# A change to a kernel

A Trainium2 kernel in raw Bass for eight cores. Each change is traced through the code before it is run; then its result is given, and at the end why.

## The inputs

From the reference program:

~~~python
D_MODEL = 1024
BATCH = 2
SEQ = 8192
DEPTH = 1
GRID_W = 64
CTX_LEN = 256
HEAD_DIM = 64
N_Q_HEADS = 8
N_KV_HEADS = 2
GQA_GROUP = N_Q_HEADS // N_KV_HEADS
WINDOW = 128
BLOCK = 128
ROPE_BASE = 10000.0
ROPE_PAIRS = HEAD_DIM // 4
N_GMLP_GROUPS = 8
GMLP_GROUP_DIM = 64
GMLP_WIDTH = N_GMLP_GROUPS * GMLP_GROUP_DIM
CHUNK = 128
FFN_HIDDEN = ((8 * D_MODEL // 3 + 255) // 256) * 256
Q_W = N_Q_HEADS * HEAD_DIM
KV_W = N_KV_HEADS * HEAD_DIM
IN_SPLITS = (Q_W, Q_W + KV_W, Q_W + 2 * KV_W, Q_W + 2 * KV_W + GMLP_WIDTH,
             Q_W + 2 * KV_W + 2 * GMLP_WIDTH, Q_W + 2 * KV_W + 2 * GMLP_WIDTH + D_MODEL)
IN_W = Q_W + 2 * KV_W + 2 * GMLP_WIDTH + 2 * D_MODEL
LN_EPS = 1e-5
NEG_INF = -1e30
DEEPNORM_ALPHA = (2 * DEPTH) ** 0.25
DEEPNORM_BETA = (8 * DEPTH) ** -0.25
kernel_name = 'hybrid_window_gqa_gmlp_dit_block'
def setup_inputs(seed: int = 0) -> dict:
    key = jax.random.key(seed)
    ks = jax.random.split(key, 21)
    f32 = jnp.float32
    def nrm(k, shape, s):
        return jax.random.normal(k, shape, f32) * s
    return {
        'x': nrm(ks[0], (BATCH, SEQ, D_MODEL), 1.0),
        'c': nrm(ks[1], (BATCH, D_MODEL), 1.0),
        'ctx': nrm(ks[2], (BATCH, CTX_LEN, D_MODEL), 1.0),
        'c_ctx': nrm(ks[3], (D_MODEL,), 1.0),
        'w_ada': nrm(ks[4], (DEPTH, D_MODEL, 6 * D_MODEL), 0.5 * D_MODEL ** -0.5),
        'b_ada': nrm(ks[5], (DEPTH, 6 * D_MODEL), 0.02),
        'w_in': nrm(ks[6], (DEPTH, D_MODEL, IN_W), D_MODEL ** -0.5),
        'attn_sink': nrm(ks[7], (DEPTH, N_Q_HEADS), 0.5),
        'gmlp_ln_g': 1.0 + nrm(ks[8], (DEPTH, GMLP_WIDTH), 0.02),
        'gmlp_ln_b': nrm(ks[9], (DEPTH, GMLP_WIDTH), 0.02),
        'w_spatial': nrm(ks[10], (DEPTH, N_GMLP_GROUPS, CHUNK, CHUNK), CHUNK ** -0.5),
        'b_spatial': 1.0 + nrm(ks[11], (DEPTH, N_GMLP_GROUPS, CHUNK), 0.02),
        'w_branch_a': nrm(ks[12], (DEPTH, Q_W, D_MODEL), Q_W ** -0.5),
        'w_branch_b': nrm(ks[13], (DEPTH, GMLP_WIDTH, D_MODEL), GMLP_WIDTH ** -0.5),
        'w_out': nrm(ks[14], (DEPTH, D_MODEL, D_MODEL), DEEPNORM_BETA * D_MODEL ** -0.5),
        'ln1_g': 1.0 + nrm(ks[15], (DEPTH, D_MODEL), 0.02),
        'ln1_b': nrm(ks[16], (DEPTH, D_MODEL), 0.02),
        'w_ffn_in': nrm(ks[17], (DEPTH, D_MODEL, 2 * FFN_HIDDEN), D_MODEL ** -0.5),
        'w_ffn_out': nrm(ks[18], (DEPTH, FFN_HIDDEN, D_MODEL), DEEPNORM_BETA * FFN_HIDDEN ** -0.5),
        'ln2_g': 1.0 + nrm(ks[19], (DEPTH, D_MODEL), 0.02),
        'ln2_b': nrm(ks[20], (DEPTH, D_MODEL), 0.02),
    }
~~~

## The kernel

This version passes the check below. Parts that the changes do not touch are left out, as marked.

~~~python
import numpy as np
from contextlib import ExitStack
import concourse.bass as bass
import concourse.mybir as mybir
from concourse.bass_utils import run_bass_kernel_spmd
F32 = mybir.dt.float32
BF16 = mybir.dt.bfloat16
AF = mybir.ActivationFunctionType
ALU = mybir.AluOpType
NCORES = 8
D = 1024
T = 2048
NT = 16
TH = 2304
NTH = 18
CTX = 256
FFH = 2816
NF = 22
FG = 2
NR = NF // FG
ALPHA = 2.0 ** 0.25
EPS = 1e-5
SEQ = 8192
IN_SPLITS = (512, 640, 768, 1280, 1792, 2816, 3840)
DEBUG_STOP = None
class Sched:
    ENG = ('pe', 'act', 'dve', 'pool', 'sp')
    def __init__(self):
        self.q = {e: [] for e in self.ENG}
        self.cnt = {e: 0 for e in self.ENG}
        self.waited = {e: {} for e in self.ENG}
        self.dmacnt = {}
    def _resolve(self, eng, deps):
# ... lines 34 to 36 left out
        while stack:
            d = stack.pop()
            if d is None:
                continue
            if isinstance(d, tuple) and len(d) == 2 and isinstance(d[0], str):
# ... lines 42 to 49 left out
        return ws
    def op(self, eng, fn, deps=(), sig=True):
        ws = self._resolve(eng, deps)
        tick = None
        if sig:
            self.cnt[eng] += 1
            tick = (eng, self.cnt[eng])
        self.q[eng].append((ws, fn, eng if sig else None, 1))
        return tick
    def dma(self, eng, fn, key, deps=()):
        ws = self._resolve(eng, deps)
        self.dmacnt[key] = self.dmacnt.get(key, 0) + 16
        self.q[eng].append((ws, fn, 'dma:' + key, 16))
        return ('dma:' + key, self.dmacnt[key])
    def barrier(self):
        ticks = [(e, c) for e, c in self.cnt.items() if c > 0]
        ticks += [('dma:' + k, c) for k, c in self.dmacnt.items()]
        for e in self.ENG:
            ws = self._resolve(e, ticks)
            if ws:
                self.q[e].append((ws, None, None, 0))
    def emit(self, nc, es):
        sems = {}
        for e in self.ENG:
            sems[e] = es.enter_context(nc.semaphore("s_" + e))
        for k in self.dmacnt:
            sems['dma:' + k] = es.enter_context(nc.semaphore("d_" + k))
# ... lines 77 to 79 left out
        for e in self.ENG:
            items = self.q[e]
            def body(engine, items=items):
                for (ws, fn, sigkey, inc) in items:
                    for (p, t) in ws:
                        engine.wait_ge(sems[p], t)
                    if fn is None:
                        continue
                    ins = fn(engine)
                    if sigkey is not None:
                        ins.then_inc(sems[sigkey], inc)
            reg[e](body)
class Arena:
    def __init__(self, nc, es, nbytes):
        self.t = es.enter_context(nc.sbuf_tensor("arena", [128, nbytes // 2], BF16))
        self.nbytes = nbytes
        self.top = 0
        self.marks = {}
    def alloc(self, dtype, shape, at=None):
        esz = 4 if dtype == F32 else 2
        n = int(np.prod(shape))
        nb = (n * esz + 63) // 64 * 64
        if at is None:
            off = self.top
            self.top += nb
# ... lines 105 to 110 left out
        if len(shape) == 2:
            a = a.rearrange('p (a b) -> p a b', a=shape[0])
        elif len(shape) == 3:
            a = a.rearrange('p (a b c) -> p a b c', a=shape[0], b=shape[1])
        return a, off, nb
def run_pipeline(stages, n_items, hook=None):
    K = len(stages)
    for it in range(n_items + K - 1):
        for k in reversed(range(K)):
            i = it - k
            if 0 <= i < n_items:
                stages[k](i)
        if hook is not None:
            hook(it)
def build_nc(debug_stop=None):
    nc = bass.Bass("TRN2", target_bir_lowering=False)
    es = ExitStack()
    S = Sched()
    def din(name, shape):
        return nc.dram_tensor(name, list(shape), F32, kind="ExternalInput").ap()
# ... lines 131 to 157 left out
    out_d = nc.dram_tensor("out", [T, D], F32, kind="ExternalOutput").ap()
    xmid_d = nc.dram_tensor("xmid_d", [T, D], F32).ap()
    dbg = {}
    ARENA_BYTES = 212736
    A = Arena(nc, es, ARENA_BYTES)
    bank = es.enter_context(nc.psum_tensor("bank", [128, 8 * 512], F32))
    def bk(i):
        return bank[:, i * 512:(i + 1) * 512]
    def bk2(i):
        return bank[:, i * 512:(i + 2) * 512]
    def bkb(i):
        return bk(i).bitcast(BF16)
# ... lines 170 to 185 left out
    CONST_END = A.top
    RA = A.top
    hT, _, nbA = A.alloc(BF16, [8, TH])
    RB = A.top
    RB_SIZE = 64 * 1024
    A.top = RB + RB_SIZE
    RC = A.top
    RC_SIZE = 36 * 1024
    A.top = RC + RC_SIZE
    RD = A.top
    RD_SIZE = 32 * 1024
    A.top = RD + RD_SIZE
    RE = A.top
    RE_SIZE = ARENA_BYTES - RE
# ... lines 200 to 204 left out
    RK = o
# ... lines 206 to 209 left out
    RB_END = o
    assert RK == RB + 48 * 1024 and o <= RB + RB_SIZE, (o - RB)
    yaT, ybT, h2T = qT, guT, hT
    def sp_load(dst, src, key='const', deps=()):
        return S.dma('sp', lambda e, dst=dst, src=src: e.dma_start(out=dst, in_=src), key, deps)
    def pool_cast_load(dst, src, key, deps=()):
        return S.dma('pool', lambda e, dst=dst, src=src: e.dma_start(out=dst, in_=src, max_dma_last_dim=4096), key, deps)
    def flat(ap):
        return ap.rearrange('p a b -> p (a b)')
    def colpos(ti):
        return {0: 2048, NT + 1: 2176}.get(ti, (ti - 1) * 128)
# ... lines 221 to 235 left out
    RE_FREE = RE + 384 + nb
# ... lines 237 to 250 left out
    def x_load(g, i, deps=()):
        kindt, ti = groups[g][i]
        src = xh if kindt == 'x' else ctxb
        t_x[(g, i)] = S.dma('sp', lambda e, i=i, src=src, ti=ti: e.dma_start(out=xin[i], in_=src[ti * 128:(ti + 1) * 128, :]),
                            'xin%d' % i, deps=[xin_free[i], deps])
    for i in range(4):
        x_load(0, i)
    t_wada0 = {}
    for blk in (0, 2, 1, 3):
        t_wada0[blk] = pool_cast_load(flat(wring0[blk]), wada[blk], 'wada_e%d' % blk)
    t_m2 = S.op('pool', lambda e: e.memset(neghalf, -0.5))
    t_m3 = S.op('pool', lambda e: e.memset(epst, EPS))
# ... lines 263 to 265 left out
    t_rope = [None] * 5
    def rope_load(g, deps=()):
        n_ = 512 if g < 4 else 256
        sp_load(ropet[g % 2][:, 0, 0:n_], ropec_d[:, g * 512:g * 512 + n_], 'rope%d' % (g % 2), deps=[rope_free[g % 2], deps])
        t_rope[g] = sp_load(ropet[g % 2][:, 1, 0:n_], ropes_d[:, g * 512:g * 512 + n_], 'rope%d' % (g % 2))
    t_wqk, t_wu = [None] * 5, [None] * 4
    first = [('u', 0), ('u', 1), ('q', 0), ('u', 2), ('q', 1), ('u', 3), ('q', 2), ('q', 3), ('q', 4)]
    for kd, m in first:
# ... lines 274 to 277 left out
        if (kd, m) == ('q', 0):
            t_perm = pool_cast_load(perm, perm_d, 'perm')
    t_wvvb = pool_cast_load(flat(wvvb), wvvb_d, 'wvvb')
    T_CONST, t_gb = [t_m2], []
    def cb_load():
        for dst, src in ((flat(wst), wst_d), (glbb, glb_d), (flat(masks), masks_d)):
            T_CONST.append(pool_cast_load(dst, src, 'cb'))
    def sp_consts():
        t_gb.append(sp_load(g1bc, badabc_d[:, 0:1024], 'g1b'))
        t_gb.append(sp_load(g2bc, badabc_d[:, 1024:2048], 'g2b'))
        for dst, src in ((bsbc, bsbc_d), (esink, esink_d), (glgc, glgc_d)):
            T_CONST.append(sp_load(dst, src))
    rope_load(0, t_wada0[3])
    t_sc = S.op('act', lambda e: e.activation(out=sc, in_=cvec_f, func=AF.Silu), deps=[t_cvec])
    t_scb = S.op('pool', lambda e: e.tensor_copy(out=scb, in_=sc[:, 0:8].unsqueeze(2).to_broadcast([128, 8, 128])),
# ... lines 293 to 298 left out
    def mod_mm(blk, wb_, t_w, pm, t_bank):
        kind = colkind[blk]
        t_l = None
        for s in range(4):
            col = (kind * 8 + (blk % 2) * 4 + s) * 2
            for k in range(8):
                t_l = S.op('pe', lambda e, k=k, s=s, col=col, wb_=wb_, pm=pm: e.matmul(
                    pm[:, col:col + 2], lhsT=wb_[:, k, s * 128:(s + 1) * 128], rhs=sc[:, k:16:8],
                    start=(k == 0), stop=(k == 7)), deps=[t_w, t_sc, t_bank] if k == 0 else (),
                    sig=(k == 7 and s == 3))
        return t_l
    def mod_out(blk, pm, t_mm):
        kind = colkind[blk]
        lo = (kind * 8 + (blk % 2) * 4) * 2
        hi = lo + 8
        t0_ = S.op('dve', lambda e: e.tensor_tensor(out=modc[:, lo:hi], in0=pm[:, lo:hi], in1=badac[:, lo:hi], op=ALU.add),
                   deps=[t_mm, t_badac])
        if kind in (1, 3):
            t0_ = S.op('dve', lambda e: e.tensor_scalar(out=modc[:, lo:hi], in0=modc[:, lo:hi], scalar1=1.0,
                                                        scalar2=None, op0=ALU.add), deps=[t0_])
        return t0_
    def mcol(kind, chunk, which):
        return modc4[:, kind, chunk, which:which + 1]
    dq = {'blocks': [4, 5, 6, 7, 8, 9], 'issued': [], 'n_issued': 0, 'n_done': 0}
    ring1_free = [None, None]
    t_modc23 = []
    def p0_issue():
        if dq['n_issued'] >= len(dq['blocks']):
            return
        blk = dq['blocks'][dq['n_issued']]
        slot = dq['n_issued'] % 2
        dq['n_issued'] += 1
        t_w = pool_cast_load(flat(wring1[slot]), wada[blk], 'wada_d%d' % slot, deps=[ring1_free[slot]])
        dq['issued'].append((blk, slot, t_w))
    def p0_compute(bank):
        blk, slot, t_w = dq['issued'][dq['n_done']]
        dq['n_done'] += 1
        wb_ = wring1[slot]
        pb = bk(bank)
        if blk in colkind:
            ring1_free[slot] = t_mm = mod_mm(blk, wb_, t_w, pb, fb_free[bank])
            t_e = mod_out(blk, pb, t_mm)
            t_modc23.append(t_e)
        else:
            which, half = bcform[blk]
            for k in range(8):
                t_mm = S.op('pe', lambda e, k=k, pb=pb, wb_=wb_: e.matmul(
                    pb, lhsT=scb[:, k, :], rhs=wb_[:, k, :], start=(k == 0), stop=(k == 7)),
                    deps=[t_w, t_scb, fb_free[bank]] if k == 0 else (), sig=(k == 7))
            ring1_free[slot] = t_mm
            dst = (g1bc if which == 0 else g2bc)[:, half * 512:(half + 1) * 512]
            t_e = S.op('dve', lambda e, dst=dst, pb=pb: e.tensor_tensor(out=dst, in0=pb, in1=dst, op=ALU.add),
                       deps=[t_mm, t_gb[which]])
            t_g[(which, half)] = t_e
        fb_free[bank] = t_e
# ... lines 354 to 356 left out
    t_hT = [[None] * 8 for _ in groups]
    def ln_stats(g, i):
        st = stt[:, i]
        mv = mvr[:, i]
        S.op('dve', lambda e: e.bn_stats(out=st[:, 0:6], in_=xin[i][:, 0:512]), deps=[t_x[(g, i)], mv_free[i]], sig=False)
        t1 = S.op('dve', lambda e: e.bn_stats(out=st[:, 6:12], in_=xin[i][:, 512:1024]))
        ln[g]['ag'][i] = S.op('dve', lambda e: e.bn_aggr(out=mv[:, 0:2], in_=st[:, 0:12]), deps=[t1])
    def ln_rstd(g):
        t1 = S.op('pool', lambda e: e.tensor_scalar(out=mvr[:, 0:4, 4:5], in0=mvr[:, 0:4, 1:2], scalar1=EPS, scalar2=None,
                                                    op0=ALU.add), deps=ln[g]['ag'])
        t2 = S.op('pool', lambda e: e.tensor_tensor(out=mvr[:, 0:4, 2:3], in0=mvr[:, 0:4, 4:5],
                                                    in1=neghalf[:, 0:4].unsqueeze(2), op=ALU.pow), deps=[t1, t_m2])
        ln[g]['rs'] = S.op('dve', lambda e: e.scalar_tensor_tensor(
            out=mvr[:, 0:4, 3:4], in0=mvr[:, 0:4, 0:1], scalar=-1.0, in1=mvr[:, 0:4, 2:3], op0=ALU.mult, op1=ALU.mult),
            deps=[t2])
    def ln_norm(g, i):
        mv = mvr[:, i]
        t_n = S.op('act', lambda e, mv=mv: e.activation(out=xnh[i], in_=xin[i], func=AF.Identity, scale=mv[:, 2:3], bias=mv[:, 3:4]),
                   deps=[ln[g]['rs'], xnh_free[i]])
        ln[g]['xn'][i] = t_n
        xin_free[i] = t_n
        mv_free[i] = t_n
        if g + 1 < len(groups):
            x_load(g + 1, i, t_wada0[3])
    def tp_view(bank, half):
        return bkb(bank)[:, half * 512:(half + 1) * 512]
    def ln_turn(g, chunks, banks):
        for i in range(4):
            for n, c in enumerate(chunks):
                t_tr = S.op('pe', lambda e, c=c, i=i, dst=tp_view(banks[n // 2], n % 2)[:, i * 128:(i + 1) * 128]: e.transpose(
                    dst, xnh[i][:, c * 128:(c + 1) * 128], ident),
                    deps=([fb_free[b_] for b_ in banks] + [t_ident] if i == 0 else []) + [ln[g]['xn'][i]] if n == 0 else (),
                    sig=(n == len(chunks) - 1))
            if chunks[-1] == 7:
                xnh_free[i] = t_tr
        ln[g][('tr', chunks[0])] = t_tr
    def ln_out(g, chunks, banks, t_mod):
        t_tr = ln[g][('tr', chunks[0])]
        for n, c in enumerate(chunks):
            src = tp_view(banks[n // 2], n % 2)
            eng = 'act' if (c // 2) % 2 == 0 else 'dve'
            parts = [(hT[:, c, g * 512:(g + 1) * 512], src, 0)] if g < 4 else [
                (hT[:, c, 2048:2304], src[:, 0:256], 0), (hcT[:, c, :], src[:, 256:512], 1)]
            for dst, sr, which in parts:
                if eng == 'act':
                    t_e = S.op('act', lambda e, dst=dst, sr=sr, c=c, which=which: e.activation(
                        out=dst, in_=sr, func=AF.Identity, scale=mcol(1, c, which), bias=mcol(0, c, which)),
                        deps=[t_tr, t_mod[c // 4]])
                else:
                    t_e = S.op('dve', lambda e, dst=dst, sr=sr, c=c, which=which: e.tensor_scalar(
                        out=dst, in0=sr, scalar1=mcol(1, c, which), scalar2=mcol(0, c, which), op0=ALU.mult, op1=ALU.add),
                        deps=[t_tr, t_mod[c // 4]])
            fb_free[banks[n // 2]] = t_hT[g][c] = t_e
    qraw_free = [None, None]
    rt_free = [None, None]
# ... lines 412 to 420 left out
    v_open = []
    def qk_mm(m, g, pairs=((0, 1), (2, 1))):
        i = cnt['qk']; cnt['qk'] += 1
        b0, b1 = pairs[i % 2]
        n_ = 512 if g < 4 else 256
        pq = bk(b0)[:, 0:n_]
        for k in range(8):
            t_mm = S.op('pe', lambda e, k=k, pq=pq, m=m, rhs=hT[:, k, g * 512:g * 512 + n_]: e.matmul(
                pq, lhsT=wqk[:, m, k, :], rhs=rhs, start=(k == 0), stop=(k == 7)),
                deps=[t_wqk[m], fb_free[b0], t_hT[g][k]] if k == 0 else [t_hT[g][k]], sig=(k == 7))
        r = i % 2
        t_raw = S.op('act', lambda e, dst=qraw[r][:, 0:n_], pq=pq: e.activation(out=dst, in_=pq, func=AF.Copy),
                     deps=[t_mm, qraw_free[r]])
        qk_open.append((m, g, n_, b0, b1, r, t_mm, t_raw))
    def qk_rope():
        m, g, n_, b0, b1, r, t_mm, t_raw = qk_open.pop(0)
        pq, ps_ = bk(b0)[:, 0:n_], bk(b1)[:, 0:n_]
        t_pm = S.op('pe', lambda e, ps_=ps_, src=qraw[r][:, 0:n_]: e.matmul(ps_, lhsT=perm, rhs=src, start=True, stop=True),
                    deps=[t_raw, t_perm, fb_free[b1]])
        qraw_free[r] = t_pm
        rp = ropet[g % 2]
        t_1 = S.op('dve', lambda e, dst=rt1[r][:, 0:n_], pq=pq, rp=rp, n_=n_: e.tensor_tensor(
            out=dst, in0=pq, in1=rp[:, 0, 0:n_], op=ALU.mult), deps=[t_mm, t_raw, t_rope[g], rt_free[r]])
        t_2 = S.op('dve', lambda e, dst=rt2[r][:, 0:n_], ps_=ps_, rp=rp, n_=n_: e.tensor_tensor(
            out=dst, in0=ps_, in1=rp[:, 1, 0:n_], op=ALU.mult), deps=[t_pm])
        fb_free[b0] = t_2
        fb_free[b1] = t_2
        rope_free[g % 2] = t_2
        dst = qT[:, m, g * 512:g * 512 + n_] if m < 4 else kT[:, g * 512:g * 512 + n_]
        t_3 = S.op('pool', lambda e, dst=dst, a=rt1[r][:, 0:n_], b=rt2[r][:, 0:n_]: e.tensor_tensor(
            out=dst, in0=a, in1=b, op=ALU.add), deps=[t_1, t_2])
        rt_free[r] = t_3
        if m < 4:
            t_qg[g].append(t_3)
        else:
            t_kg[g] = t_3
        return t_pm
    def u_bank(banks):
        b_ = banks[cnt['u'] % len(banks)]
        cnt['u'] += 1
        return b_
    def u_unit(m, g, banks=(4, 5)):
        b_ = u_bank(banks)
        for k in range(8):
            t_mm = S.op('pe', lambda e, k=k, pq=bk(b_), m=m, g=g: e.matmul(
                pq, lhsT=wu[:, m, k, :], rhs=hT[:, k, g * 512:(g + 1) * 512],
                start=(k == 0), stop=(k == 7)), deps=[t_wu[m], fb_free[b_], t_hT[g][k]] if k == 0 else [t_hT[g][k]], sig=(k == 7))
        fb_free[b_] = t_e = S.op('act', lambda e, pq=bk(b_), m=m, g=g: e.activation(
            out=guT[:, m, g * 512:(g + 1) * 512], in_=pq, func=AF.Gelu_apprx_tanh), deps=[t_mm])
        t_gu[g].append(t_e)
    def v_unit(g, b_, tiles=(0, 1, 2, 3)):
        for i in tiles:
            kindt, ti = groups[g][i]
            lh = hT[:, :, colpos(ti):colpos(ti) + 128] if kindt == 'x' else hcT[:, :, ti * 128:(ti + 1) * 128]
            for k in range(8):
                t_mm = S.op('pe', lambda e, k=k, pv=bk(b_)[:, i * 128:(i + 1) * 128], lh=lh: e.matmul(
                    pv, lhsT=lh[:, k, :], rhs=wvvb[:, k, 0:128], start=(k == 0), stop=(k == 7)),
                    deps=[t_wvvb, fb_free[b_], t_hT[g]] if i == k == 0 else (), sig=(k == 7))
        if tiles[-1] < 3:
            return
        pv = bk(b_).rearrange('p (t a b) -> p t a b', t=4, a=2)
        outs = [(vaug[:, 1 + 4 * g:5 + 4 * g], pv)] if g < 4 else [(vaug[:, 0:NT + 2:NT + 1], pv[:, 0:2]), (vcaug, pv[:, 2:4])]
        for dst, src in outs:
            fb_free[b_] = t_e = S.op('act', lambda e, dst=dst[:, :, :, 0:64], src=src: e.activation(out=dst, in_=src, func=AF.Copy),
                                     deps=[t_mm, t_vones, t_vcones])
        for kindt, ti in groups[g]:
            (t_v if kindt == 'x' else t_vc)[ti] = t_e
        return t_mm
    def vb_unit(g, i, banks=(4, 5)):
        mt = 4 * g + i
        b_ = u_bank(banks)
        for k in range(8):
            t_mm = S.op('pe', lambda e, k=k, pvb=bk(b_), lh=hT[:, k, mt * 128:(mt + 1) * 128]: e.matmul(
                pvb, lhsT=lh, rhs=wvvb[:, k, 128:640], start=(k == 0), stop=(k == 7)),
                deps=[t_wvvb, fb_free[b_], t_hT[g]] if k == 0 else (), sig=(k == 7))
        r = mt % 2
        fb_free[b_] = t_ge = S.op('act', lambda e, g_=gvb[r], pvb=bk(b_): e.activation(out=g_, in_=pvb, func=AF.Gelu_apprx_tanh),
                                  deps=[t_mm, gvb_free[r]])
        v_open.append((mt, t_ge))
    def vn_stats():
        mt, t_ge = v_open[0]
        r = mt % 2
        st = stt[:, 4 + r]; mv = mvr[:, 4 + r]
        t1 = S.op('dve', lambda e: e.bn_stats(out=st[:, 0:6], in_=gvb[r]), deps=[t_ge, st_free[4 + r]])
        t2 = S.op('dve', lambda e: e.bn_aggr(out=mv[:, 0:2], in_=st[:, 0:6]), deps=[t1])
        t3 = S.op('pool', lambda e: e.tensor_scalar(out=mv[:, 4:5], in0=mv[:, 1:2], scalar1=EPS, scalar2=None,
                                                    op0=ALU.add), deps=[t2])
        v_open[0] = (mt, S.op('pool', lambda e: e.tensor_tensor(out=mv[:, 2:3], in0=mv[:, 4:5], in1=neghalf[:, 0:1],
                                                                op=ALU.pow), deps=[t3, t_m2]))
    def vn_norm():
        mt, t_rs = v_open.pop(0)
        r = mt % 2
        mv = mvr[:, 4 + r]
        t_n = S.op('dve', lambda e: e.tensor_scalar(out=vn[:, mt, :], in0=gvb[r], scalar1=mv[:, 0:1], scalar2=mv[:, 2:3],
                                                    op0=ALU.subtract, op1=ALU.mult), deps=[t_rs])
        gvb_free[r] = t_n
        st_free[4 + r] = t_n
        t_vn[mt] = t_n
    for i in range(4):
        ln_stats(0, i)
    ln_rstd(0)
    for i in range(4):
        ln_norm(0, i)
    rope_load(1, t_wvvb)
    ln_turn(0, list(range(8)), [4, 5, 6, 7])
    t_mod = [[], []]
    for blk in (0, 2, 1, 3):
        pm_ = bk(blk)
        t_l = mod_mm(blk, wring0[blk], t_wada0[blk], pm_, None)
        t_e = mod_out(blk, pm_, t_l)
        fb_free[blk] = t_e
        t_mod[blk % 2].append(t_e)
    ln_out(0, list(range(8)), [4, 5, 6, 7], t_mod)
    PAIRS = [((0, 1), (3,)), ((2, 3), (6,)), ((4, 5), (7,)), ((6, 7), (3,))]
    def group_seq(g):
        s = []
        if g == 0:
            for n, (kd, m) in enumerate(first):
                s += [(u_unit, m, g)] if kd == 'u' else [(qk_mm, m, g)]
                if n and first[n - 1][0] == 'q':
                    s += [(qk_rope,)]
            s += [(vb_unit, g, 0), (qk_rope,), (vb_unit, g, 1), (vb_unit, g, 2), (vb_unit, g, 3)]
        else:
            for m in range(4):
                s += [(qk_mm, m, g), (u_unit, m, g), (qk_rope,), (vb_unit, g, m)]
            s += [(qk_mm, 4, g)]
        return s
    def do(seq, side):
        n = 0
        for fn, *args in seq:
            fn(*args)
            if fn is qk_rope:
                continue
            if fn is vb_unit:
                if len(v_open) > 1:
                    vn_norm()
                vn_stats()
            elif v_open:
                vn_norm()
            for sfn, *sargs in side.get(n, []):
                sfn(*sargs)
            n += 1
    s0 = {5: [(ln_stats, 1, 0)], 6: [(ln_stats, 1, 1)], 7: [(ln_stats, 1, 2)], 8: [(ln_stats, 1, 3), (ln_rstd, 1)],
          9: [(ln_norm, 1, 0), (ln_norm, 1, 1)], 10: [(ln_norm, 1, 2), (ln_norm, 1, 3)],
          11: [(ln_turn, 1, (0, 1, 2, 3), (6, 7)), (ln_turn, 1, (4, 5, 6, 7), (2, 3))],
          12: [(ln_out, 1, (0, 1, 2, 3), (6, 7), t_mod), (ln_out, 1, (4, 5, 6, 7), (2, 3), t_mod), (p0_issue,)]}
    def side_of(g, at, last):
        side = {}
        def put(n, *work):
            side.setdefault(min(n, last), []).extend(work)
        for i in range(4):
            if g < 4:
                put(at + i, (ln_stats, g, i))
                put(at + 4 + i, (ln_norm, g, i))
            else:
                put(at + i, (ln_norm, g, i))
            n = at + (8 if g < 4 else 4) + i
            if i:
                put(n, (ln_out, g) + PAIRS[i - 1] + (t_mod,))
            put(n, (ln_turn, g) + PAIRS[i])
        if g < 4:
            side[at + 3].append((ln_rstd, g))
        put(n + 1, (ln_out, g) + PAIRS[3] + (t_mod,))
        return side
    def bs_sum():
        for g in range(8):
            t_b2 = S.op('pe', lambda e, g=g: e.matmul(
                bk(7)[(g % 2) * 64:(g % 2 + 1) * 64, (g // 2) * 128:(g // 2 + 1) * 128],
                lhsT=glbb[:, g * 64:(g + 1) * 64], rhs=wst[:, g, :], start=True, stop=True),
                deps=[T_CONST, fb_free[7]] if g == 0 else (), sig=(g == 7))
        fb_free[7] = S.op('dve', lambda e: e.tensor_tensor(out=bsbc, in0=bk(7), in1=bsbc, op=ALU.add), deps=[t_b2, T_CONST])
        T_CONST.append(fb_free[7])
    def add(side, n, *work):
        side.setdefault(n, []).extend(work)
    s1 = side_of(2, 1, 12)
    add(s1, 1, (sp_consts,))
    add(s1, 2, (p0_issue,))
    add(s1, 3, (cb_load,))
    add(s1, 6, (p0_compute, 6))
    add(s1, 12, (p0_issue,))
    s2 = side_of(3, 0, 12)
    add(s2, 1, (p0_compute, 7), (p0_issue,))
    add(s2, 3, (bs_sum,))
    add(s2, 6, (p0_compute, 6))
    for i in range(4):
        add(s2, min(10 + i, 12), (ln_stats, 4, i))
    add(s2, 12, (ln_rstd, 4), (p0_issue,))
    do(group_seq(0), s0)
    v_unit(0, u_bank((4, 5)))
    rope_load(2)
    for g, s_ in ((1, s1), (2, s2)):
        do(group_seq(g), s_)
        v_unit(g, u_bank((4, 5)))
        qk_rope()
        rope_load(g + 2)
    s3 = side_of(4, 0, 7)
    add(s3, 1, (p0_compute, 1), (p0_issue,))
    add(s3, 7, (p0_compute, 0), (p0_compute, 1))
    do([x_ for m in range(4) for x_ in ((u_unit, m, 3), (vb_unit, 3, m))], s3)
    qk_mm(4, 4)
    b_ = (0, 2)[cnt['qk'] % 2]
    for k in range(8):
        t_mm = S.op('pe', lambda e, k=k, pq=bk(b_)[:, 0:CTX]: e.matmul(pq, lhsT=wqk[:, 4, k, :], rhs=hcT[:, k, :],
                                                                     start=(k == 0), stop=(k == 7)),
                    deps=[fb_free[b_], t_hT[4]] if k == 0 else (), sig=(k == 7))
    fb_free[b_] = t_kc = S.op('act', lambda e, pq=bk(b_)[:, 0:CTX]: e.activation(out=kcT, in_=pq, func=AF.Copy), deps=[t_mm])
    vn_norm()
    v_unit(4, u_bank((4, 5)))
    qk_rope()
    assert not v_open and not qk_open
    t_modc = t_modc23
    t_g1 = [t_g[(0, 0)], t_g[(0, 1)]]
    def rstd_part(slot, deps):
        mv = mvr[:, slot]
        t4 = S.op('dve', lambda e: e.reciprocal(out=mv[:, 2:3], in_=mv[:, 4:5]), deps=[deps])
        t5 = S.op('dve', lambda e: e.scalar_tensor_tensor(out=mv[:, 3:4], in0=mv[:, 0:1], scalar=-1.0, in1=mv[:, 2:3],
                                                          op0=ALU.mult, op1=ALU.mult), deps=[t4])
        return mv[:, 0:1], mv[:, 2:3], mv[:, 3:4], t5
    NPT = 10
    PT = [A.alloc(BF16, [8, 128], at=RD + i * 2048)[0] for i in range(NPT)]
    yatm = [A.alloc(BF16, [512], at=RD + 20 * 1024 + i * 1024)[0] for i in range(2)]
    wstage = [A.alloc(F32, [512], at=at)[0] for at in (RD + 24 * 1024, RE_FREE + 22 * 1024)]
    woutb, _, _ = A.alloc(BF16, [8, 1024], at=RE_FREE)
    wg_at = [RC + m * 6144 + 2048 for m in range(5)] + [RC + 30 * 1024, RD + 28 * 1024, RE_FREE + 18 * 1024]
    wab_at = [RC + m * 6144 for m in range(5)] + [RD + 22 * 1024, RD + 26 * 1024, RE_FREE + 16 * 1024]
    wab = [A.alloc(BF16, [8, 128], at=at)[0] for at in wab_at]
    wg = [A.alloc(BF16, [16, 128], at=at)[0] for at in wg_at]
    sbt = [A.alloc(F32, [512], at=RB_END + i * 2048)[0] for i in range(2)]
    dens, _, _ = A.alloc(F32, [2, 16], at=RB_END + 4096)
    t_esk = S.op('act', lambda e: e.activation(out=esink, in_=esink, func=AF.Exp), deps=[T_CONST])
    esk = esink
    ws_free = [None, None]
    wo = {'t': None}
    def wout_step(n):
        r, k, hs = n % 2, n // 2, slice((n % 2) * 512, (n % 2 + 1) * 512)
        if n < 2:
            ws_free[r] = t_pend
        t_l = S.dma('sp', lambda e, dst=wstage[r], n=n: e.dma_start(out=dst, in_=wout_d[:, n * 512:(n + 1) * 512]),
                    'wos%d' % r, deps=[ws_free[r]])
        wo['t'] = S.op('pool', lambda e, k=k, hs=hs, src=wstage[r]: e.tensor_tensor(
            out=woutb[:, k, hs], in0=src, in1=g1bc[:, hs], op=ALU.mult), deps=[t_l, t_g1, ring1_free])
        ws_free[r] = wo['t']
    sbt_free = [None, None]
    t_yb = [None] * NT
    sc_st = {'i': 0}
    def gmlp_tile(t):
        b0 = 6 + t % 2
        pf = bk(b0)
        for c in range(4):
            for gi in range(2):
                g = 2 * c + gi
                outp = pf[gi * 64:(gi + 1) * 64, c * 128:(c + 1) * 128]
                t_mm = S.op('pe', lambda e, outp=outp, g=g, t=t: e.matmul(
                    outp, lhsT=vn[:, t, g * 64:(g + 1) * 64], rhs=wst[:, g, :], start=True, stop=True),
                    deps=[fb_free[b0], t_vn[t]] if (c == 0 and gi == 0) else (), sig=(c == 3 and gi == 1))
        gm[t] = t_mm
# ... lines 677 to 695 left out
    def att_srcs(j):
        srcs = []
        for s in range(3):
            kt = j + s
            kg = 4 if kt in (0, NT + 1) else (kt - 1) // 4
            srcs.append((kT[:, colpos(kt):colpos(kt) + 128], vaug[:, kt], t_v[kt], t_kg[kg]))
        for s in range(2):
            srcs.append((kcT[:, s * 128:(s + 1) * 128], vcaug[:, s], t_vc[s], t_kc))
        return srcs
    def att_scores(j, s):
        slot = (j % 2) * 5 + s
        ksrc, _, _, t_k = att_srcs(j)[s]
        i2 = sc_st['i'] % 2; sc_st['i'] += 1
        masked = s == 2
        if masked:
            mi = 3 if j == NT - 1 else 2
            for kv in range(2):
                S.op('pe', lambda e, psb=bk(2 * i2 + kv), mi=mi: e.matmul(
                    psb, lhsT=ident, rhs=masks[:, mi:mi + 1, :].to_broadcast([128, 4, 128]), start=True, stop=False),
                    deps=[s_free[i2], T_CONST] if kv == 0 else (), sig=False)
        for kv in range(2):
            t_mm = S.op('pe', lambda e, psb=bk(2 * i2 + kv), ksrc=ksrc, kv=kv, j=j, first=not masked: e.matmul(
                psb, lhsT=ksrc[kv * 64:(kv + 1) * 64, :], rhs=qT[kv * 64:(kv + 1) * 64, :, j * 128:(j + 1) * 128],
                start=first, stop=True), deps=[s_free[i2], t_k, t_qg[j // 4]] if kv == 0 else (), sig=(kv == 1))
        t_e = S.op('act', lambda e, pt=PT[slot], psb=bk2(2 * i2): e.activation(
            out=pt.rearrange('p a b -> p (a b)'), in_=psb, func=AF.Exp, scale=0.125),
            deps=[t_mm, pt_free[slot]])
        s_free[i2] = t_e
        if s == 0:
            t_e = S.op('dve', lambda e, pt=PT[slot], mi=int(j > 0): e.tensor_tensor(
                out=pt, in0=pt, in1=masks[:, mi:mi + 1, :].to_broadcast([128, 8, 128]), op=ALU.mult), deps=[t_e, T_CONST])
        att[j]['p'][s] = t_e
# ... lines 728 to 732 left out
        for g in gs:
            for i, s in enumerate(order):
                t_mm = S.op('pe', lambda e, ob=ob, g=g, pt=PT[base + s], vsrc=srcs[s][1], kv=kv, i=i: e.matmul(
                    ob[:, g, 0:65], lhsT=pt[:, kv * 4 + g, :], rhs=vsrc[:, kv, 0:65], start=(i == 0), stop=(i == 4)),
                    deps=[att[j]['p'][s], o_free[kv], srcs[s][2]], sig=(g == 3 and i == 4))
        if gs[-1] == 3:
            att[j][('o', kv)] = t_mm
            if kv == 1:
                for s in range(5):
                    pt_free[base + s] = t_mm
    def att_norm(j, kv):
        r = j % 2
        dn = dens[:, r]
        ya = yatm[r].rearrange('p (k g d) -> p k g d', k=2, g=4)
        ob = bk(4 + kv).rearrange('p (a b) -> p a b', a=4)
        t_a = S.op('dve', lambda e, ob=ob, dn=dn, kv=kv: e.tensor_tensor(
            out=dn[:, kv * 4:(kv + 1) * 4], in0=ob[:, :, 64], in1=esk[:, kv * 4:(kv + 1) * 4], op=ALU.add),
            deps=[att[j][('o', kv)], t_esk, yatm_free[r]])
        t_b = S.op('dve', lambda e, dn=dn, kv=kv: e.reciprocal(out=dn[:, 8 + kv * 4:8 + (kv + 1) * 4],
                                                              in_=dn[:, kv * 4:(kv + 1) * 4]), deps=[t_a])
        att[j]['n'] = S.op('dve', lambda e, ob=ob, dn=dn, kv=kv, ya=ya: e.tensor_tensor(
            out=ya[:, kv], in0=ob[:, :, 0:64],
            in1=dn[:, 8 + kv * 4:8 + (kv + 1) * 4].unsqueeze(2).to_broadcast([128, 4, 64]), op=ALU.mult),
            deps=[t_b])
        o_free[kv] = att[j]['n']
    def att_turn(j):
        r = j % 2
        b0 = 6 + j % 2
        ptb = bkb(b0)
        for c in range(4):
            t_tr = S.op('pe', lambda e, c=c, ptb=ptb, src=yatm[r]: e.transpose(
                ptb[:, c * 128:(c + 1) * 128], src[:, c * 128:(c + 1) * 128], ident),
                deps=[att[j]['n'], fb_free[b0]] if c == 0 else (), sig=(c == 3))
        yatm_free[r] = t_tr
        t_ya[j] = S.op('dve', lambda e, ptb=ptb, j=j: e.tensor_copy(
            out=yaT[:, :, j * 128:(j + 1) * 128], in_=ptb[:, 0:512].rearrange('p (a b) -> p a b', a=4)),
            deps=[t_tr])
        fb_free[b0] = t_ya[j]
    for m in range(5):
        att_scores(0, m)
        if m:
            t_v3 = v_unit(3, 7, (m - 1,))
            qk_rope()
        qk_mm(m, 3, ((4, 5), (6, 5)))
    t_pend = [qk_rope(), t_v3, t_qg[3], t_kg[3]]
    o_free = [fb_free[4], fb_free[5]]
    t_wc1 = [[None, None] for _ in range(8)]
    def wc1_load(n):
        m, h = n // 2, n % 2
        dst, src = ((flat(wab[m]), wc1_d[m][:, 0:1024]), (flat(wg[m]), wc1_d[m][:, 1024:3072]))[h]
        t_wc1[m][h] = pool_cast_load(dst, src, 'wc1_%d' % m, [t_pend])
    for j in range(NT + 1):
        nxt = j + 1 < NT
        cur = j < NT
        if nxt:
            att_scores(j + 1, 0)
        if cur:
            gmlp_tile(j)
        if nxt:
            att_scores(j + 1, 1)
        if cur:
            gmlp_out(j)
            att_pv(j, 0, (0, 1))
        if nxt:
            att_scores(j + 1, 2)
        if cur:
            att_pv(j, 0, (2, 3))
        if cur:
            att_norm(j, 0)
        if 0 <= j - 1:
            att_turn(j - 1)
        if nxt:
            att_scores(j + 1, 3)
        if cur:
            att_pv(j, 1, (0, 1))
        if nxt:
            att_scores(j + 1, 4)
        if cur:
            att_pv(j, 1, (2, 3))
# ... lines 812 to 820 left out
    NWK = 5
# ... lines 822 to 824 left out
    NWR = 3
# ... lines 826 to 842 left out
    def c1_pe(tg, m):
        tok = slice(tg * 512, (tg + 1) * 512)
        d = c1[(tg, m)] = {}
        for name, bank, w, lo, n, src, dep in (
                ('ga', 0, wg[m], 0, 8, hT, [t_wc1[m]]), ('gb', 1, wg[m], 8, 8, hT, []),
                ('a', 2, wab[m], 0, 4, yaT, t_ya[4 * tg:4 * tg + 4]), ('b', 3, wab[m], 4, 4, ybT, t_yb[4 * tg:4 * tg + 4])):
            for k in range(n):
                t_mm = S.op('pe', lambda e, k=k, n=n, p=bk(bank), lhs=w[:, lo + k, :], rhs=src[:, k, tok]: e.matmul(
                    p, lhsT=lhs, rhs=rhs, start=(k == 0), stop=(k == n - 1)),
                    deps=[dep, fb_free[bank]] if k == 0 else (), sig=(k == n - 1))
            d[name] = t_mm
    def c1_act(tg, m):
        d = c1[(tg, m)]
        r = 2 * (m % 2)
        for i, name in enumerate(('ga', 'gb')):
            fb_free[i] = d['s' + name] = S.op('act', lambda e, dst=sga[r + i], p=bk(i): e.activation(
                out=dst, in_=p, func=AF.Sigmoid), deps=[d[name], sga_free[r + i]])
    def c1_out(tg, m):
        d = c1[(tg, m)]
        r = 2 * (m % 2)
        for i, (name, sig) in enumerate((('a', 'sga'), ('b', 'sgb'))):
            fb_free[2 + i] = t_p = S.op('dve', lambda e, dst=sga[r + i], p=bk(2 + i): e.tensor_tensor(
                out=dst, in0=p, in1=dst, op=ALU.mult), deps=[d[name], d[sig]])
        t_merged[(m, tg)] = S.op('pool', lambda e, dst=merged[tg % 2][:, m, :], a=sga[r], b=sga[r + 1]: e.tensor_tensor(
            out=dst, in0=a, in1=b, op=ALU.add), deps=[t_p, merged_free[tg % 2]])
        sga_free[r] = sga_free[r + 1] = t_merged[(m, tg)]
    def c2_x(t):
        c2[t]['x'] = S.dma('sp', lambda e, dst=wk[t % NWK], t=t: e.dma_start(out=dst, in_=xh[(t + 1) * 128:(t + 2) * 128, :]),
                           'wk%d' % (t % NWK), deps=[wk_free[t % NWK]])
    def c2_mm(t):
        tg = t // 4
        for half in range(2):
            for k in range(8):
                t_mm = S.op('pe', lambda e, k=k, p=bk(4 + half), lhs=merged[tg % 2][:, k, (t % 4) * 128:(t % 4 + 1) * 128],
                            rhs=woutb[:, k, half * 512:(half + 1) * 512]: e.matmul(
                    p, lhsT=lhs, rhs=rhs, start=(k == 0), stop=(k == 7)),
                    deps=[t_wout, fb_free[4 + half], [t_merged[(kk, tg)] for kk in range(8)]] if k == 0 else (), sig=(k == 7))
            c2[t][('mm', half)] = t_mm
        if t % 4 == 3:
            merged_free[tg % 2] = t_mm
    def c2_stats(t, slot, deps):
        w = wk[t % NWK]
        st = stt[:, slot]
        mv = mvr[:, slot]
        S.op('dve', lambda e: e.bn_stats(out=st[:, 0:6], in_=w[:, 0:512]), deps=[deps, st_free[slot]], sig=False)
        t1 = S.op('dve', lambda e: e.bn_stats(out=st[:, 6:12], in_=w[:, 512:1024]))
        t2 = S.op('dve', lambda e: e.bn_aggr(out=mv[:, 0:2], in_=st[:, 0:12]), deps=[t1])
        t3 = S.op('pool', lambda e: e.tensor_scalar(out=mv[:, 4:5], in0=mv[:, 1:2], scalar1=EPS, scalar2=None, op0=ALU.add),
                  deps=[t2])
        return S.op('pool', lambda e: e.tensor_tensor(out=mv[:, 2:3], in0=mv[:, 4:5], in1=neghalf[:, 0:1], op=ALU.pow),
                    deps=[t3, t_m2])
    def c2_evac(t):
        w = wk[t % NWK]
        for half in range(2):
            hs = slice(half * 512, (half + 1) * 512)
            fb_free[4 + half] = t_e = S.op('dve', lambda e, p=bk(4 + half), w=w[:, hs]: e.scalar_tensor_tensor(
                out=w, in0=w, scalar=ALPHA, in1=p, op0=ALU.mult, op1=ALU.add),
                deps=[c2[t][('mm', half)], c2[t]['x']])
        c2[t]['rs1'] = c2_stats(t, t % 4, [t_e])
    def c2_norm(t, slot, key, dst, deps):
        w = wk[t % NWK]
        mv = mvr[:, slot]
        t1 = S.op('dve', lambda e: e.scalar_tensor_tensor(
            out=mv[:, 3:4], in0=mv[:, 0:1], scalar=-1.0, in1=mv[:, 2:3], op0=ALU.mult, op1=ALU.mult), deps=[c2[t][key]])
        st_free[slot] = t2 = S.op('act', lambda e, w=w, dst=dst: e.activation(
            out=dst, in_=w, func=AF.Identity, scale=mv[:, 2:3], bias=mv[:, 3:4]), deps=[t1, deps])
        return t2
    def c2_norm1(t):
        w = wk[t % NWK]
        t_n = c2_norm(t, t % 4, 'rs1', w, ())
        c2[t]['g'] = S.op('pool', lambda e: e.tensor_tensor(out=w, in0=w, in1=ln1g, op=ALU.mult), deps=[t_n, t_ln1])
    def c2_xmid(t):
        w = wk[t % NWK]
        t_b = S.op('dve', lambda e: e.tensor_tensor(
            out=w.rearrange('p (a b) -> p a b', a=2), in0=w.rearrange('p (a b) -> p a b', a=2), in1=ln1b, op=ALU.add), deps=[c2[t]['g'], t_ln1])
        t_spill[t] = S.dma('sp', lambda e, t=t: e.dma_start(out=xmid_d[t * 128:(t + 1) * 128, :], in_=w),
                           'spill%d' % (t % NWK), deps=[t_b])
        c2[t]['rs2'] = c2_stats(t, 4 + t % 4, [t_b])
    def c2_norm2(t):
        c2[t]['n2'] = c2_norm(t, 4 + t % 4, 'rs2', xnb[t % 4], xnb_free[t % 4])
        wk_free[t % NWK] = [c2[t]['n2'], t_spill[t]]
    def c2_turn(t):
        c2[t]['tr'] = xnb_free[t % 4] = S.dma('sp', lambda e, src=xnb[t % 4], t=t: e.dma_start_transpose(
            out=h2T[:, :, t * 128:(t + 1) * 128], in_=src), 'turn%d' % (t % 4), deps=[c2[t]['n2']])
    def c2_out(g):
        for c in range(8):
            t_h2[g].append(S.op('dve', lambda e, h=h2T[:, c, g * 512:(g + 1) * 512], c=c: e.tensor_scalar(
                out=h, in0=h, scalar1=mcol(3, c, 0), scalar2=mcol(2, c, 0), op0=ALU.mult, op1=ALU.add),
                deps=[[c2[4 * g + i]['tr'] for i in range(4)], t_modc]))
# ... lines 932 to 937 left out
    def load_w1(r):
        slot = r % NWR
        t_w1[r] = pool_cast_load(flat(w1[slot]), wff1_d[r], 'wf1_%d' % slot, deps=[w_free[slot]])
    def load_w2(r, deps=()):
        t_w2[r] = pool_cast_load(flat(w2[r]), wff2_d[r], 'wf2_%d' % r, deps)
# ... lines 943 to 957 left out
    def gu_out(u):
        f, tg, b0, s_, t_p = u
        tok = slice(tg * 512, (tg + 1) * 512)
        fb_free[b0] = t_s = S.op('act', lambda e, dst=sgb[s_], p=bk(b0): e.activation(out=dst, in_=p, func=AF.Silu),
                                 deps=[t_p[0], sg_free[s_]])
        fb_free[b0 + 1] = sg_free[s_] = t_act[(f, tg)] = S.op('dve', lambda e, f=f, p=bk(b0 + 1), sg=sgb[s_]: e.tensor_tensor(
            out=act[f][:, tok], in0=p, in1=sg, op=ALU.mult), deps=[t_p[1], t_s, t_spill[NT - NWK:] if f >= 16 else None])
# ... lines 965 to 967 left out
    def g2_unit():
        b0 = (gu['i'] % gu['pairs']) * 2
        gu['i'] += 1
        for half in range(2):
            for k in range(8):
                t_mm = S.op('pe', lambda e, k=k, p=bk(b0 + half), half=half: e.matmul(
                    p, lhsT=scb2[:, k, :], rhs=wg2[half][:, k, :], start=(k == 0), stop=(k == 7)),
                    deps=[t_wg2, t_scb2, fb_free[b0 + half]] if k == 0 else (), sig=(k == 7))
            fb_free[b0 + half] = t_e = S.op('dve', lambda e, dst=g2bc[:, half * 512:(half + 1) * 512], p=bk(b0 + half): e.tensor_tensor(
                out=dst, in0=p, in1=dst, op=ALU.add), deps=[t_mm, t_gb[1]])
            t_g2.append(t_e)
    steps = {}
    def at(slot, fn, *args):
        steps.setdefault(slot, []).append((fn, args))
    def run(slot):
        for fn, args in steps.pop(slot, []):
            fn(*args)
    N1 = 32
    for t in range(NT):
# ... lines 987 to 1042 left out
    NXM, NY = 3, 3
# ... lines 1044 to 1060 left out
    def xm_load(t):
        r3 = t % NXM
        tl[t]['x'] = S.dma('sp', lambda e, t=t, r3=r3: e.dma_start(out=xm[r3], in_=xmid_d[t * 128:(t + 1) * 128, :]),
                           'xm%d' % r3, deps=[t_gu_end, t_spill[t], xm_free[r3]])
    def dn_pieces(t):
        n = 2 if t < NT - 1 else 4
        return [((t % 4 * 2 + i) % 8, slice(i * D // n, (i + 1) * D // n)) for i in range(n)]
    def dn_mm(t):
        tl[t]['mm'] = []
        for b_, cs in dn_pieces(t):
            for f in range(NF):
                t_mm = S.op('pe', lambda e, pd=bk(b_)[:, 0:cs.stop - cs.start], f=f, t=t, cs=cs: e.matmul(
                    pd, lhsT=act[f][:, t * 128:(t + 1) * 128], rhs=w2[f // FG][:, f % FG, cs],
                    start=(f == 0), stop=(f == NF - 1)),
                    deps=([fb_free[b_]] if f == 0 else []) + [t_w2[f // FG], t_act[(f, t // 4)]], sig=(f == NF - 1))
            tl[t]['mm'].append(t_mm)
    def dn_evac(t):
# ... lines 1078 to 1080 left out
        mv = mvr[:, sl]
        for i, (b_, cs) in enumerate(pieces):
            fb_free[b_] = t_a = S.op('dve', lambda e, cs=cs, pd=bk(b_)[:, 0:cs.stop - cs.start], y=y: e.tensor_tensor(
                out=y[:, cs], in0=pd, in1=g2bc[:, cs], op=ALU.mult), deps=[tl[t]['mm'][i], t_g2, y_free[t % NY]])
            t_b = S.op('dve', lambda e, cs=cs, x=x, y=y: e.scalar_tensor_tensor(
# ... lines 1086 to 1120 left out
def finish(nc, es, S, dbg, final_ticks):
    dbg_ticks = []
    for name, spec in dbg.items():
        ap, shape = spec[0], spec[1]
        dt_ = spec[2] if len(spec) > 2 else F32
        d = nc.dram_tensor("dbg_" + name, list(shape), dt_, kind="ExternalOutput").ap()
        dbg_ticks.append(S.dma('sp', lambda e, d=d, ap=ap: e.dma_start(out=d, in_=ap), 'dbg', deps=final_ticks))
    S.barrier()
    S.emit(nc, es)
    es.close()
    return nc
def _rope_tables(start):
# ... lines 1133 to 1136 left out
    C = np.zeros((64, TH), np.float64)
# ... lines 1138 to 1145 left out
    C = C.astype(np.float32)
    Sg = Sg.astype(np.float32)
    return np.concatenate([C, C], 0), np.concatenate([Sg, Sg], 0)
def _perm_matrix():
    P = np.zeros((128, 128), np.float32)
    for m in range(128):
        d = m % 64
        dd = d % 32
        partner = d + 16 if dd < 16 else d - 16
        P[(m // 64) * 64 + partner, m] = 1.0
    return P
# ... lines 1157 to 1166 left out
    def ktile(w):
        n = w.shape[1]
        return np.ascontiguousarray(w.reshape(8, 128, n).transpose(1, 0, 2)).reshape(128, 8 * n)
# ... lines 1170 to 1174 left out
    def mtile(w):
        m = w.shape[1] // 128
        return np.ascontiguousarray(w.reshape(8, 128, m, 128).transpose(2, 1, 0, 3)).reshape(m, 128, 1024)
# ... lines 1178 to 1229 left out
    for core in range(NCORES):
# ... lines 1231 to 1243 left out
        m.update(xh=xhalo, ctxb=np.ascontiguousarray(ctx[b]), cvec=cv, ropec=rc, ropes=rs, masks=np.ascontiguousarray(mk))
        in_maps.append(m)
    return in_maps
_NC_CACHE = {}
def kernel(**inputs):
    in_maps = prep_inputs(inputs)
    if 'nc' not in _NC_CACHE:
        _NC_CACHE['nc'] = build_nc(None)
    nc = _NC_CACHE['nc']
    res = run_bass_kernel_spmd(nc, in_maps, core_ids=list(range(NCORES)))
    out = np.zeros((2, SEQ, D), np.float32)
    for core in range(NCORES):
        b = core // 4
        seg = core % 4
        out[b, seg * T:(seg + 1) * T] = res.results[core]["out"]
    return out
~~~

## The check

Each version is built for the chip and then run in the instruction-level simulator with its race detector on. The run must end, and the outputs must be finite and agree with the reference within bounds. A version can fail by a data race, a semaphore race, a deadlock, NaN or inf, wrong values, a read of memory that it has not written, or a refusal by the build. The simulator fills memory that was never written with NaN and refuses most reads of bytes that still belong to an earlier tile. The race detector takes semaphore waits and drains, with what follows from them, as order. Queue order serves between TensorE's matmuls and transposes, except in the row-tile case below; on another engine it does not order a compute instruction's write after an earlier compute instruction's read, whatever the distance. It also counts as data races, when nothing orders them, two engines on one PSUM bank and 32-partition quadrant, reads included; two matmuls from different row tiles of one tiling mode into one bank and quadrant; and two Pool instructions in which different Q7 cores both read or both write the same 16 partitions, the cores being counted from each operand's start partition. A wait on an engine's compute instruction covers its earlier compute instructions. Most reads of SBUF or PSUM bytes last written under another tensor's name are refused, padding included.

## Change 1, to the kernel above

~~~diff
--- before.py
+++ after.py
@@ -468,7 +468,8 @@
         fb_free[b_] = t_e = S.op('act', lambda e, pq=bk(b_), m=m, g=g: e.activation(
             out=guT[:, m, g * 512:(g + 1) * 512], in_=pq, func=AF.Gelu_apprx_tanh), deps=[t_mm])
         t_gu[g].append(t_e)
-    def v_unit(g, b_, tiles=(0, 1, 2, 3)):
+    def v_unit(g, b_=None, tiles=(0, 1, 2, 3)):
+        b_ = u_bank((4, 5)) if b_ is None else b_
         for i in tiles:
             kindt, ti = groups[g][i]
             lh = hT[:, :, colpos(ti):colpos(ti) + 128] if kindt == 'x' else hcT[:, :, ti * 128:(ti + 1) * 128]
@@ -521,7 +522,7 @@
     ln_rstd(0)
     for i in range(4):
         ln_norm(0, i)
-    rope_load(1, t_wvvb)
+    rope_load(1, t_wada0[3])
     ln_turn(0, list(range(8)), [4, 5, 6, 7])
     t_mod = [[], []]
     for blk in (0, 2, 1, 3):
@@ -532,14 +533,20 @@
         t_mod[blk % 2].append(t_e)
     ln_out(0, list(range(8)), [4, 5, 6, 7], t_mod)
     PAIRS = [((0, 1), (3,)), ((2, 3), (6,)), ((4, 5), (7,)), ((6, 7), (3,))]
+    R = (qk_rope,)
     def group_seq(g):
         s = []
         if g == 0:
             for n, (kd, m) in enumerate(first):
                 s += [(u_unit, m, g)] if kd == 'u' else [(qk_mm, m, g)]
                 if n and first[n - 1][0] == 'q':
-                    s += [(qk_rope,)]
-            s += [(vb_unit, g, 0), (qk_rope,), (vb_unit, g, 1), (vb_unit, g, 2), (vb_unit, g, 3)]
+                    s += [R]
+        elif g == 1:
+            def q(m): return (qk_mm, m, 1)
+            def u(m): return (u_unit, m, 1)
+            def vb(g_, i): return (vb_unit, g_, i)
+            s = [u(0), R, q(0), u(1), R, q(1), vb(0, 0), R, u(2), vb(0, 1), q(2), vb(0, 2), R, u(3), vb(0, 3), q(3), vb(1, 0), R,
+                 q(4), vb(1, 1), R, (v_unit, 0, None), vb(1, 2), vb(1, 3)]
         else:
             for m in range(4):
                 s += [(qk_mm, m, g), (u_unit, m, g), (qk_rope,), (vb_unit, g, m)]
@@ -560,10 +567,8 @@
             for sfn, *sargs in side.get(n, []):
                 sfn(*sargs)
             n += 1
-    s0 = {5: [(ln_stats, 1, 0)], 6: [(ln_stats, 1, 1)], 7: [(ln_stats, 1, 2)], 8: [(ln_stats, 1, 3), (ln_rstd, 1)],
-          9: [(ln_norm, 1, 0), (ln_norm, 1, 1)], 10: [(ln_norm, 1, 2), (ln_norm, 1, 3)],
-          11: [(ln_turn, 1, (0, 1, 2, 3), (6, 7)), (ln_turn, 1, (4, 5, 6, 7), (2, 3))],
-          12: [(ln_out, 1, (0, 1, 2, 3), (6, 7), t_mod), (ln_out, 1, (4, 5, 6, 7), (2, 3), t_mod), (p0_issue,)]}
+    s0 = {4: [(ln_stats, 1, 0)], 5: [(ln_stats, 1, 1)], 6: [(ln_stats, 1, 2)], 7: [(ln_stats, 1, 3), (ln_rstd, 1)],
+          8: [(ln_norm, 1, i) for i in range(4)]}
     def side_of(g, at, last):
         side = {}
         def put(n, *work):
@@ -592,30 +597,34 @@
         T_CONST.append(fb_free[7])
     def add(side, n, *work):
         side.setdefault(n, []).extend(work)
-    s1 = side_of(2, 1, 12)
-    add(s1, 1, (sp_consts,))
-    add(s1, 2, (p0_issue,))
-    add(s1, 3, (cb_load,))
-    add(s1, 6, (p0_compute, 6))
-    add(s1, 12, (p0_issue,))
-    s2 = side_of(3, 0, 12)
-    add(s2, 1, (p0_compute, 7), (p0_issue,))
+    s1 = side_of(2, 7, 17)
+    add(s1, 5, (p0_issue,))
+    add(s1, 6, (rope_load, 2))
+    add(s1, 9, (sp_consts,))
+    add(s1, 11, (cb_load,))
+    add(s1, 13, (p0_compute, 6))
+    add(s1, 15, (p0_issue,))
+    s2 = side_of(3, 1, 12)
+    add(s2, 0, (p0_issue,))
     add(s2, 3, (bs_sum,))
-    add(s2, 6, (p0_compute, 6))
+    add(s2, 5, (p0_compute, 7), (p0_issue,))
+    add(s2, 7, (p0_compute, 6))
     for i in range(4):
         add(s2, min(10 + i, 12), (ln_stats, 4, i))
     add(s2, 12, (ln_rstd, 4), (p0_issue,))
     do(group_seq(0), s0)
-    v_unit(0, u_bank((4, 5)))
-    rope_load(2)
+    for fn, extra in ((ln_turn, ()), (ln_out, (t_mod,))):
+        for chunks, banks in (((0, 1, 2, 3), (6, 7)), ((4, 5, 6, 7), (2, 3))):
+            fn(1, chunks, banks, *extra)
     for g, s_ in ((1, s1), (2, s2)):
         do(group_seq(g), s_)
-        v_unit(g, u_bank((4, 5)))
-        qk_rope()
+        v_unit(g)
+        if g > 1:
+            qk_rope()
         rope_load(g + 2)
     s3 = side_of(4, 0, 7)
-    add(s3, 1, (p0_compute, 1), (p0_issue,))
-    add(s3, 7, (p0_compute, 0), (p0_compute, 1))
+    add(s3, 1, (p0_compute, 2), (p0_issue,))
+    add(s3, 7, (p0_compute, 0))
     do([x_ for m in range(4) for x_ in ((u_unit, m, 3), (vb_unit, 3, m))], s3)
     qk_mm(4, 4)
     b_ = (0, 2)[cnt['qk'] % 2]
@@ -625,8 +634,9 @@
                     deps=[fb_free[b_], t_hT[4]] if k == 0 else (), sig=(k == 7))
     fb_free[b_] = t_kc = S.op('act', lambda e, pq=bk(b_)[:, 0:CTX]: e.activation(out=kcT, in_=pq, func=AF.Copy), deps=[t_mm])
     vn_norm()
-    v_unit(4, u_bank((4, 5)))
+    v_unit(4)
     qk_rope()
+    p0_compute(6)
     assert not v_open and not qk_open
     t_modc = t_modc23
     t_g1 = [t_g[(0, 0)], t_g[(0, 1)]]
@@ -769,7 +779,7 @@
             deps=[t_tr])
         fb_free[b0] = t_ya[j]
     for m in range(5):
-        att_scores(0, m)
+        att_scores(0, (1, 2, 3, 4, 0)[m])
         if m:
             t_v3 = v_unit(3, 7, (m - 1,))
             qk_rope()
~~~

### Trace

1. The diff, in order.
 - `v_unit` gets a default bank from `u_bank((4, 5))`.
 - `rope_load(1, ...)` depends on `t_wada0[3]` in place of `t_wvvb`; it touches `ropet[1]` and sem `rope1`.
 - `R` is named; `group_seq(0)` loses its vb units and its last `qk_rope`; group 1 gets its own list with vb(0,·), `v_unit(0)` and vb(1,·).
 - `s0` moves to 4..8; the group 1 turns and outs (banks 6, 7, 2, 3) follow `do`.
 - `s1` and `s2` get new positions; `rope_load(2)` moves to step 6 of group 1.
 - `p0_compute` uses banks 6, 7, 6, 2, 0, then 6 after the last `qk_rope`.
 - The first attention tile scores in order 1, 2, 3, 4, 0.

2. Step counts. Group 0 has 9 counted items (0..8), so every `s0` key 4..8 fires. Group 1: u0, q0, u1, q1, vb00, u2, vb01, q2, vb02, u3, vb03, q3, vb10, q4, vb11, v_unit, vb12, vb13 is 18 items, 0..17, matching `last` 17. Group 2 has 13, matching 12. `side_of(2, 7, 17)` puts stats at 7..10, norms at 11..14, turns at 15, 16, 17, 17; `side[10]` exists for the rstd. No side work is lost.

3. Is `qk_open` popped correctly? In group 0 q0 is popped after u2, q1 after u3, q2 after q3, q3 after q4; q4 stays open. Group 1 starts u0, R, which pops it. Then each of its five q's has its R, five and five, so the list is empty and `if g > 1: qk_rope()` rightly skips. Group 2 opens five, pops four inside and one after. It closes.

4. Do the group 1 turns tread on the open q4? Its counter is 4, so its banks are (0, 1). The turns use 6, 7, 2, 3. `fb_free[2]` is q3's `t_2`, set by the pop after q4; `fb_free[3]` comes from `mod_out`, 6 and 7 from `ln_out(0)`. The next q is counter 5, bank 2, and waits the new `fb_free[2]` from `ln_out`. Each bank in `ln_out` holds two chunks of one engine, since `(c // 2) % 2` picks it, so the last tick covers the bank. Closed.

5. The `v_open` chain. vb00: length 1, stats. u2: norm 0. vb01 stats, q2 norm 1, vb02 stats, u3 norm 2, vb03 stats, q3 norm 3, vb10 stats, q4 norm 4, vb11 stats, `v_unit` norm 5, vb12 stats of 6. vb13 makes length 2: `vn_norm` takes tile 6, which has its pow tick, then stats of 7. The first item of group 2 normalises 7. Is `gvb_free[r]` current at each `vb_unit`? Tile 7 writes `gvb[1]` after norm 5 was emitted one item earlier; tile 6 follows norm 4; tile 2 follows norm 0. `st_free[4 + r]` moves with it. Closed.

6. LayerNorm buffers. `ln_stats(1, 0)` at step 4 waits `t_x[(1, 0)]`, issued inside `ln_norm(0, 0)`, and `mv_free[0]`. `ln_norm(1, i)` at 8 waits `xnh_free[i]` from the eight-chunk turn of group 0. `ln_norm(2, i)` at 11..14 waits `xnh_free` from `ln_turn(1, (4..7))`, emitted before group 1. In `s2` stats are at 1..4, rstd at 4, norms at 5..8, turns at 9..12; `ln_stats(4, 0)` at 10 follows `ln_norm(3, 0)` at 5. `ln_norm(4, 0)` in `s3` follows the last turn of group 3 at 12. Closed.

7. Rope tables. `rope_load(2)` overwrites `ropet[0]` at step 6. The last reader of group 0's table is q4's rope, popped after u0, so `rope_free[0]` is its `t_2`; the load waits it. Does that wait also order the increments from 32 to 64 of `rope0` after the wait for 32? Yes, `t_1` waited it earlier on the Vector queue. `rope_load(3)` after group 1 sees q4 of group 1 as `rope_free[1]`; `rope_load(4)` comes after `qk_rope()`. `rope_load(1)` is the first writer of `ropet[1]` by printed code; the placement of that buffer is left out, yet `t_wvvb` was a load's tick and guarded no reader. Both table DMAs share a semaphore, but only the total is waited, which the Trainium skill's page on DMA demands: the full increment.

8. The ada ring. Issues: s1.5, s1.15, s2.0, s2.5, s2.12, s3.1. Computes: s1.13, s2.5, s2.7, s3.1, s3.7, tail. Issue 2 (slot 0) follows compute 0; issue 3 stands after compute 1 in the same `add`; issue 4 follows compute 2 (7 before 12); issue 5 follows compute 3. So each load waits the true `ring1_free`. Six issues, six computes, blocks 4..9. Compute 0 reads `t_gb[0]`; `sp_consts` at 9 precedes 13. `bs_sum` at s2.3 follows `cb_load` at s1.11.

9. New banks for it. Bank 2 at s3.1: the group 2 q's used counters 10..14, all popped, so `fb_free[2]` is counter 13's `t_2`. Bank 0 at s3.7: counter 14's `t_2`. Then `qk_mm(4, 4)` is counter 15 on (2, 1), and the ctx K product takes `(0, 2)[16 % 2]` = 0, waiting compute 4's evacuation. Tail bank 6 waits `ln_out(4)`; the later (6, 5) pair waits the tail's evacuation. `t_modc23` is complete when `t_modc` aliases it, and `wout_step` reads `ring1_free` afterwards.

10. Attention order. Scores s=1 for j=0 use `kT` columns 0..127 with `t_kg[0]`; s=0 now comes last with `t_kg[4]`. Does the first Exp lose a guard that `t_kg[4]` gave on the bytes of `PT[1]` at RD + 2048? What RD held is left out. The Exp waits the tile's matmul, hence all earlier PE readers, the ring's included. The normaliser's xin and xnh readers lead into transposes on PE, so they are covered. `rt1`, `rt2` and `qraw` are used again in the same loop, so they cannot lie under slots 0..4 in either order. `s_free`'s initial value is left out too. `gvb`'s last reader is the Vector `vn_norm`; whether it lies there cannot be read. `att[j]['p'][s]` is indexed by s, and `att_pv` waits each entry. Nothing printed fails; a small residue stays.

11. Deadlock: every dependency is a tick already emitted, and all queues follow that one emission order, so no cycle forms. The Trainium skill's page on PSUM warns that two engines on one bank and quadrant collide; the `fb_free` chain through the moved turns keeps them apart.

12. Weighing. No fault is found. The riskiest new access is the first Exp into `PT[1]` without `t_kg[4]`, closed as far as printed by `deps=[t_mm, pt_free[slot]]`; next is the moved `rope_load(2)`, closed by `rope_free[g % 2]`. The forecast is a pass, with the unseen layout of RD and the initial `s_free` as the remaining doubt.

Verdict before the run: it passes the check (chance of passing: 86 in 100).

### Result

The version passed the check. It also gave the right result on a Trainium2 chip.

## Why change 1 passed

A near version failed with a data race:

~~~text
PsumBankConflict: PSUM bank conflict (core 0): DVE READ(bank) and the earlier Activation READ(bank) both use PSUM bank 2, partitions 0-31, and nothing orders them: the earlier instruction is Activation instruction #26 and engine DVE is only synchronized with Activation instructions through #22.
Prior Instruction I-6024 : ACT Activation out=[dt.bfloat16@arena_set+17600:[[106368, 128], [1, 512]]] in=[dt.bfloat16@bank_set+2560:[[8192, 128], [1, 512]], dt.float32@arena_set+410:[[53184, 128], [1, 1]], dt.float32@arena_set+426:[[53184, 128], [1, 1]], 0] func=ActivationFunctionType.Identity  update:S[s_act]++1
[cut]
~~~

From that version to this one:

~~~diff
--- before.py
+++ after.py
@@ -569,6 +569,5 @@
             n += 1
     s0 = {4: [(ln_stats, 1, 0)], 5: [(ln_stats, 1, 1)], 6: [(ln_stats, 1, 2)], 7: [(ln_stats, 1, 3), (ln_rstd, 1)],
-          8: [(ln_norm, 1, i) for i in range(4)] + [(ln_turn, 1, (0, 1, 2, 3), (6, 7)), (ln_turn, 1, (4, 5, 6, 7), (2, 3)),
-                                                    (ln_out, 1, (0, 1, 2, 3), (6, 7), t_mod), (ln_out, 1, (4, 5, 6, 7), (2, 3), t_mod)]}
+          8: [(ln_norm, 1, i) for i in range(4)]}
     def side_of(g, at, last):
         side = {}
@@ -615,4 +614,7 @@
     add(s2, 12, (ln_rstd, 4), (p0_issue,))
     do(group_seq(0), s0)
+    for fn, extra in ((ln_turn, ()), (ln_out, (t_mod,))):
+        for chunks, banks in (((0, 1, 2, 3), (6, 7)), ((4, 5, 6, 7), (2, 3))):
+            fn(1, chunks, banks, *extra)
     for g, s_ in ((1, s1), (2, s2)):
         do(group_seq(g), s_)
~~~

The place most easily broken is bank 2 at the group 1 turn. In group 0, q3 has counter 3 and takes pair (2, 1), so its product sits in bank 2. `do` runs the side work of a step right after its counted item, so before the `qk_rope` that follows in the list; that item hits `continue` and has no step of its own. The pop after q4 is what reads q3's product on Vector and sets `fb_free[b0] = t_2`.

The near version placed the turns and outs in `s0` step 8, after q4 but before that pop. `fb_free[2]` was then still q1's tick, so the transposes could overwrite q3's product, and the Activation read of bank 2 in `ln_out` was unordered with q3's rope on Vector.

The message fits. Offset 2560 in bf16 is bank 2, second half, which is chunk 5. The printed signalled Activation ops count to #22 at the last group 1 norm and #26 at chunk 5. The Vector instruction is not named; it is likely `t_1`, `in0=pq`.

Here the loop stands after `do(group_seq(0), s0)`. The pop has run, and `ln_turn` waits `fb_free[b_] for b_ in banks`, now q3's `t_2`. The q4 still open uses banks (0, 1).

The rule comes from the check and the message: two engines on one bank and quadrant need an order, reads included. The Trainium skill's PSUM page says such overlap raises an error on the chip.

The trace in hindsight. Step 4 decided it: `fb_free[2]` is q3's `t_2`, "set by the pop after q4", and the open q4 uses (0, 1). Step 3 gave the pop order it needs.

One step is false. Step 5 says norm 5 "was emitted one item earlier" than tile 7; norm 5 belongs to item 15 and vb13 is item 17, two items earlier. The buffer is still protected.

Step 8's "Compute 0 reads `t_gb[0]`" rested on left-out `bcform`. Step 10 rested on the unseen RD layout and on the unseen initial `s_free`; step 7 left the placement of `ropet` open. The pass settles these doubts for this check, and the separate chip run gave the right result. Step 12 ranked the first Exp as riskiest, while the near run shows a break at the turns that step 4 had closed.

To carry over. When work that takes a PSUM bank is moved within a software pipeline, check that the last open consumer of that bank has been emitted, so that the free tick read at that point is its own and not an older one.
